# A change to a kernel

A Trainium2 kernel in raw Bass. Each change is traced through the code before it is run; then its result is given, and at the end why.

## The inputs

From the reference program:

~~~python
D_MODEL = 1024
BATCH = 1
SEQ = 256
DEPTH = 2
HEAD_DIM = 64
ROPE_THETA = 10000.0
LN_EPS = 1e-5
A_HEADS = 8
IDX_HEADS = 8
IDX_DIM = 32
DSA_TOPK = 256
DSA_QBLOCK = 128
B_HEADS = 8
B_GROUPS = ((128, 1), (512, 4), (2048, 16))
B_QBLOCK = 128
C_HEADS = 8
MOBA_BLOCK = 256
MOBA_TOPK = 3
MOBA_QCHUNK = 32
N_EXPERTS = 64
N_GROUPS = 8
TOPK_GROUPS = 4
TOP_K = 8
EXPERT_DIM = 256
SHARED_DIM = 256
ROUTED_SCALE = 2.5
ALPHA = (2 * DEPTH) ** 0.25
BETA = (8 * DEPTH) ** -0.25
IN_WIDTHS = (A_HEADS * HEAD_DIM, HEAD_DIM, HEAD_DIM, IDX_HEADS * IDX_DIM, IDX_DIM, IDX_HEADS,
             B_HEADS * HEAD_DIM, B_HEADS * HEAD_DIM, B_HEADS * HEAD_DIM,
             C_HEADS * HEAD_DIM, C_HEADS * HEAD_DIM, C_HEADS * HEAD_DIM,
             D_MODEL, D_MODEL, D_MODEL)
IN_WIDTH = sum(IN_WIDTHS)
kernel_name = 'hybrid_dsa_dilated_moba_moe_block'
F32 = jnp.float32
_drawn_inputs = setup_inputs
def setup_inputs(seed: int = 0) -> dict:
    key = jax.random.key(seed)
    ks = jax.random.split(key, 24)
    D, L = D_MODEL, DEPTH
    nrm = lambda k, shape, s: jax.random.normal(k, shape, F32) * s
    return {
        'x': nrm(ks[0], (BATCH, SEQ, D), 1.0),
        'c': nrm(ks[1], (BATCH, D), 1.0),
        'ada_w': nrm(ks[2], (L, D, 6 * D), 0.1 * D ** -0.5),
        'ada_b': nrm(ks[3], (L, 6 * D), 0.01),
        'w_in': nrm(ks[4], (L, D, IN_WIDTH), D ** -0.5),
        'ik_norm_g': 1.0 + nrm(ks[5], (L, IDX_DIM), 0.02),
        'ik_norm_b': nrm(ks[6], (L, IDX_DIM), 0.02),
        'w_br_a': nrm(ks[7], (L, A_HEADS * HEAD_DIM, D), (A_HEADS * HEAD_DIM) ** -0.5),
        'w_br_b': nrm(ks[8], (L, B_HEADS * HEAD_DIM, D), (B_HEADS * HEAD_DIM) ** -0.5),
        'w_br_c': nrm(ks[9], (L, C_HEADS * HEAD_DIM, D), (C_HEADS * HEAD_DIM) ** -0.5),
        'w_out': nrm(ks[10], (L, D, D), BETA * D ** -0.5),
        'ln1_g': 1.0 + nrm(ks[11], (L, D), 0.02),
        'ln1_b': nrm(ks[12], (L, D), 0.02),
        'w_router': nrm(ks[13], (L, D, N_EXPERTS), D ** -0.5),
        'router_bias': nrm(ks[14], (L, N_EXPERTS), 0.01),
        'w_gate': nrm(ks[15], (L, N_EXPERTS, D, EXPERT_DIM), D ** -0.5),
        'w_up': nrm(ks[16], (L, N_EXPERTS, D, EXPERT_DIM), D ** -0.5),
        'w_down': nrm(ks[17], (L, N_EXPERTS, EXPERT_DIM, D), BETA * EXPERT_DIM ** -0.5),
        'ws_gate': nrm(ks[18], (L, D, SHARED_DIM), D ** -0.5),
        'ws_up': nrm(ks[19], (L, D, SHARED_DIM), D ** -0.5),
        'ws_down': nrm(ks[20], (L, SHARED_DIM, D), BETA * SHARED_DIM ** -0.5),
        'ln2_g': 1.0 + nrm(ks[21], (L, D), 0.02),
        'ln2_b': nrm(ks[22], (L, D), 0.02),
    }
def setup_inputs(seed=0):
    import zlib
    import numpy as np
    out = dict(_drawn_inputs(seed))
    spreads = {}
    factors = {}
    for name, (base, spread) in spreads.items():
        noise = np.random.default_rng([zlib.crc32(name.encode()), seed]).standard_normal(out[name].shape)
        drawn = base * np.exp(spread * noise) if base else spread * noise
        out[name] = __import__('jax').numpy.asarray(drawn.astype(out[name].dtype))
    for name, factor in factors.items():
        out[name] = (out[name] * factor).astype(out[name].dtype)
    return out
~~~

## The kernel

This version passes the check below. Parts that the changes do not touch are left out, as marked.

~~~python
from contextlib import ExitStack
import concourse.bass as bass
from concourse import mybir
F32 = mybir.dt.float32
F32R = mybir.dt.float32r
ALU = mybir.AluOpType
ACT = mybir.ActivationFunctionType
AX = mybir.AxisListType
P = 128
NEG = -1.0e30
SELECTED = -5.0e29
LIMIT = 64
def build(nc, x, cT, ada_w, adaT_b, ada_b, w_in, ik_gb, w_br_a, w_br_b, w_br_c, w_out, ln_gb,
          w_router, router_bias, w_gate, w_up, w_down, ws_gate, ws_up, ws_down,
          ident_c, perm_c, rope_c, ropei_tok_c, mask_c, lnT_c, before_c, slot_c, out):
    L, D, WIN = w_in.shape
    S = x.shape[0]
    E, F = w_gate.shape[1], w_gate.shape[3]
    DH, IH, ID = 64, 8, 32
    KD = D // P
    KF = F // P
    NT = S // P
    SC = 512
    HC = 3 * 8
    TOPK_ROUNDS = 64 // 8
    ALPHA = float((2 * L) ** 0.25)
    EPS = 1e-5
    SCALE = float(DH) ** -0.5
    KEYS = [P * (t + 1) for t in range(NT)]
    KOFF = [0, P]
    KALL = sum(KEYS)
# ... lines 32 to 49 stand in the diff
                  (l, "ln", 1), (l, "scratch", 0)]
    UNITS, UNIT = 6, KD * F
    ONE_UNIT = ("br", "ln", "router", "sh_d", "scratch")
    N_DMAS = {"sh_gu": 2, "ln": 2, "scratch": 0}
    start, landed, before_in = {}, {}, {}
    owner, count, pos = [None] * UNITS, [0] * UNITS, 0
    for it in items:
        size = 1 if it[1] in ONE_UNIT else 2
# ... lines 58 to 65 left out
    WIN_AT = {"qa": A_Q, "small": A_SMALL, "qb": B_Q, "kb": B_K, "vb": B_V, "qc": C_Q, "kc": C_K, "vc": C_V}
    NROPE, NTOK, NIDX, NGB = 23, 6, NT * IH, 3 * KD
    CAP = 64
    NP = E // 2
    with ExitStack() as ctx:
        def sb(name, shape, dt=F32):
            return ctx.enter_context(nc.sbuf_tensor(name, shape, dt))
        def sem(name):
            return ctx.enter_context(nc.semaphore(name))
        pb = ctx.enter_context(nc.psum_tensor("pb", [P, 8, 512], F32))
        ring = sb("ring", [P, UNITS * UNIT])
        experts = sb("experts", [P, 2, 2, 3, KD * F])
        xs = sb("xs", [P, NT, D])
        with ExitStack() as shared:
# ... lines 80 to 82 left out
            acc = fp32("acc", [P, 2, SC])
            yacc = fp32("yacc", [P, NT, D])
# ... lines 85 to 88 left out
        y_half = sb("y_half", [P, 2, D], F32R)
# ... lines 90 to 99 left out
        g_bc = sb("g_bc", [P, 2, D])
        modT = sb("modT", [P, L, 4, KD])
        adaT_bias = sb("adaT_bias", [P, L, 4, KD])
        ikgb = sb("ikgb", [P, L, 2, ID])
        rbias = sb("rbias", [P, L, E])
        lnT = sb("lnT", [P, L, 2, 2, KD])
        turnT = sb("turnT", [P, 2, KD])
        silu_c = sb("silu_c", [P, 3, KD])
# ... lines 108 to 116 left out
        before = sb("before", [P, P])
# ... lines 118 to 121 left out
        lend = experts[:, 1].rearrange("p e m n -> p (e m n)")
        at = [0]
        def part(*shape):
# ... lines 125 to 127 left out
            a = lend[:, at[0]:at[0] + n]
            at[0] += n
            assert at[0] <= 2 * 3 * KD * F
# ... lines 131 to 135 left out
        qT = [part(4, S) for _ in range(3)]
        kT = [part(1, S), part(4, S), part(4, S)]
        v_a = part(NT, DH)
        v_b = part(NT, 512)
        v_c = part(NT, 512)
        oT = [part(4, S) for _ in range(3)]
        qiT = part(2, S)
        kiT = part(S)
# ... lines 144 to 148 left out
        pT = part(2, KALL)
        raw = eh[:].rearrange("p (a n) -> p a n", a=2)
        ropetmp = hbuf[:, 512:1024].rearrange("p (a n) -> p a n", a=2)
        hT = hbuf[:, 0:KF * S].rearrange("p (k n) -> p k n", k=KF)
        ki_rows = sb("ki_rows", [P, NT, ID + IH])
        ki_tmp = sb("ki_tmp", [P, NT, ID])
        ki_prod = sb("ki_prod", [P, 4, NT, ID // 2])
        ki_done = sb("ki_done", [P, 1])
        wi = sb("wi", [P, NT, IH])
        mv = sb("mv", [P, NT, 2])
        ve = small[:, 2:4]
# ... lines 160 to 166 stand in the diff
            (before[:], before_c), (slots[:], slot_c),
            (ikgb[:].rearrange("p l a i -> p (l a i)"), ik_gb.rearrange("l a i -> (l a i)").partition_broadcast(P)),
            (rbias[:].rearrange("p l e -> p (l e)"), router_bias.rearrange("l e -> (l e)").partition_broadcast(P)),
        ]
        N_CONSTS = len(CONST_LOADS)
        consts_landed = sem("consts_landed")
        c_landed = sem("c_landed")
        ring_landed = [sem(f"ring_landed{u}") for u in range(UNITS)]
        gu_landed = [sem(f"gu_landed{i}") for i in range(2)]
        wd_landed = [sem(f"wd_landed{i}") for i in range(2)]
# ... lines 177 to 182 stand in the diff
        acc_ready = sem("acc_ready")
        mod_done = sem("mod_done")
        mod_read = sem("mod_read")
        xT_done = sem("xT_done")
        uT_lo = sem("uT_lo")
        uT_hi = sem("uT_hi")
        turnT_ready = sem("turnT_ready")
        xn_ready = sem("xn_ready")
# ... lines 191 to 227 left out
        def per_layer(name):
            return [sem(f"{name}{l}") for l in range(L)]
# ... lines 230 to 243 left out
        class Chain:
            def __init__(self, eng, s):
                self.eng, self.s, self.n, self.turn = eng, s, 0, 0
            def __call__(self, ins):
                ins.then_inc(self.s, 1)
                self.n += 1
                self.eng.wait_ge(self.s, self.turn + self.n)
# ... lines 251 to 256 stand in the diff
            a = ring_ap(l, ("scratch", 0))
            return (a[:, 0:D].rearrange("p (k s) -> p k s", k=KD),
                    a[:, D:D + F],
                    a[:, D + F:D + 2 * F],
                    a[:, D + 2 * F:D + 3 * F].rearrange("p (k s) -> p k s", k=KF),
                    weigh)
        block = ctx.enter_context(nc.Block())
        @block.sync
        def _(sp):
            def used(item):
                l, kind, j = item
                rope_at = {"qa": 4, "qb": 11, "kb": 15, "qc": 19, "kc": 23}
                tok_at = {"small": 2, "vb": 4, "vc": 6}
                if kind == "ada":
                    sp.wait_ge(acc_ready, ada_order.index((l, j)) + 1)
                elif kind in rope_at:
                    sp.wait_ge(proj_done, NROPE * l + rope_at[kind])
                elif kind in tok_at:
                    sp.wait_ge(tok_done, NTOK * l + tok_at[kind])
                elif kind in ("gate", "br"):
                    sp.wait_ge(gb_done, NGB * l + 4 * (j + 1))
                elif kind == "wout":
                    sp.wait_ge(y_done, 4 * l + 3 + j)
                elif kind == "ln":
                    sp.wait_ge(norm_done, 2 * l + j + 1)
                elif kind == "sh_gu":
                    sp.wait_ge(sh_gu_done, l + 1)
                elif kind == "router":
                    sp.wait_ge(router_done, l + 1)
                elif kind == "sh_d":
                    sp.wait_ge(sh_down, l + 1)
                else:
                    sp.wait_ge(norm_done, 2 * l + 2)
            def load_item(item):
# ... lines 291 to 293 left out
                for it in sorted(before_in[item], key=items.index):
                    used(it)
                dst, s = ring_ap(l, (kind, j)), ring_landed[start[item]]
                if kind == "ada":
                    sp.dma_start(dst.rearrange("p (k c) -> p k c", k=KD),
                                 ada_w[l, :, j * SC:(j + 1) * SC].rearrange("(p k) c -> p k c", k=KD)).then_inc(s, 16)
                elif kind in WIN_AT or kind == "gate":
                    c0 = WIN_AT[kind] if kind in WIN_AT else G_A + j * SC
                    w = SMALL if kind == "small" else SC
                    sp.dma_start(dst.rearrange("p (k c) -> p k c", k=KD)[:, :, 0:w],
                                 w_in[l, :, c0:c0 + w].rearrange("(p k) c -> p k c", k=KD)).then_inc(s, 16)
                elif kind == "br":
                    w, c0 = (w_br_a, w_br_b, w_br_c)[j // 2], (j % 2) * SC
                    sp.dma_start(dst.rearrange("p (b c) -> p b c", b=4),
                                 w[l, :, c0:c0 + SC].rearrange("(b p) c -> p b c", p=P)).then_inc(s, 16)
                elif kind == "wout":
                    sp.dma_start(dst.rearrange("p (k c) -> p k c", k=KD),
                                 w_out[l, :, j * SC:(j + 1) * SC].rearrange("(k p) c -> p k c", p=P)).then_inc(s, 16)
                elif kind == "ln":
                    for m in range(2):
                        sp.dma_start(dst[:, m * D:(m + 1) * D], ln_gb[l, j, m].partition_broadcast(P)).then_inc(s, 16)
                elif kind == "sh_gu":
                    for m, w in enumerate((ws_gate, ws_up)):
                        sp.dma_start(dst[:, m * UNIT:(m + 1) * UNIT], w[l].rearrange("(p k) c -> p (k c)", k=KD)).then_inc(s, 16)
                elif kind == "sh_d":
                    sp.dma_start(dst, ws_down[l].rearrange("(p k) c -> p (k c)", k=KF)).then_inc(s, 16)
                else:
                    sp.dma_start(dst[:, 0:KD * E], w_router[l].rearrange("(p k) c -> p (k c)", k=KD)).then_inc(s, 16)
            def load_pair(l, slot, e0, used=None):
                if used is not None:
                    sp.wait_ge(gu_free, used)
                for m, w in enumerate((w_gate, w_up)):
                    sp.dma_start(experts[:, slot, :, m, :],
                                 w[l, bass.ds(e0, 2)].rearrange("e (p k) c -> p e (k c)", k=KD)).then_inc(gu_landed[slot], 16)
                if used is not None:
                    sp.wait_ge(wd_free, used)
                sp.dma_start(experts[:, slot, :, 2, :],
                             w_down[l, bass.ds(e0, 2)].rearrange("e (p k) c -> p e (k c)", k=KF)).then_inc(wd_landed[slot], 16)
            EARLY = 2
            at = 0
            for l in range(L):
# ... lines 335 to 342 stand in the diff
                load_pair(l, 1, 2)
                if l < L - 1:
                    for _ in range(EARLY):
                        load_item(items[at])
                        at += 1
                with sp.Fori(1, NP // 2) as i:
                    for slot in range(2):
                        load_pair(l, slot, i * 4 + 2 * slot, i * 2 + (NP * l + slot - 1))
            sp.wait_ge(norm_done, 2 * L)
            sp.dma_start(out.rearrange("(t p) d -> p t d", p=P), xs[:]).then_inc(out_stored, 16)
            sp.wait_ge(out_stored, 16)
        @block.gpsimd
        def _(pool):
# ... lines 356 to 361 left out
            for l in range(L):
                if l:
                    pool.wait_ge(norm_done, 2 * l)
                for m, piece in enumerate((2, 5)):
                    pool.dma_start(g_bc[:, m, :], ada_b[l, piece * D:(piece + 1) * D].partition_broadcast(P))\
                        .then_inc(gbias_landed, 16)
                rstd(5 * l + 1, None)
                for i in range(HC):
                    pool.wait_ge(den_ready, HC * l + i + 1)
                    for t in range(NT):
                        a = lg[:, i % 4, KOFF[t]:KOFF[t] + KEYS[t]]
                        ins = nc.gpsimd.tensor_scalar(a, a, rden[:, i % 4, t:t + 1], 1.0, ALU.mult, ALU.mult)
# ... lines 374 to 377 left out
        def _(pe):
# ... lines 379 to 392 left out
            def modulation(l, j):
                a = ada_order.index((l, j))
                pe.wait_ge(acc_ready, a + 1)
                if j // 2 in (2, 5):
                    ins = mm(pb[:, 6, :], ones[:], acc[:, a % 2, :], start=True, stop=True)
                else:
                    q = (0, 1, None, 2, 3)[j // 2]
                    h = 64 * (j % 2)
                    for k in range(KD):
                        ins = mm(pb[h:h + 64, 7, q * KD + k:q * KD + k + 1], acc[:, a % 2, k::KD], ones[:, 0:1],
                                 start=True, stop=True)
                ins.then_inc(mod_done, 1)
# ... lines 405 to 410 left out
            def projections(l):
                r = turned_upto = 0
                for n, (name, blocks) in enumerate(zip(GROUPS, BLOCKS)):
                    mods = list(ada_with[l][n])
                    wait_item(pe, l, (name, 0))
                    w = ring_ap(l, (name, 0)).rearrange("p (k c) -> p k c", k=KD)
# ... lines 417 to 431 left out
                    if name in ("small", "vb", "vc"):
                        g = ("small", "vb", "vc").index(name)
                        for t in range(NT):
                            if g:
                                pe.wait_ge(tok_read, NTOK * l + 2 * (g - 1) + t + 1)
                                pe.wait_ge(relu_ready, NIDX * (l + 1))
                            lhs = lambda k: uT[:, k, t * P:(t + 1) * P]
                            if g == 0:
                                contract(pb[:, 4 + t, 0:DH], lhs, lambda k: w[:, k, DH:2 * DH], KD)
                                ins = contract(pb[:, 4 + t, DH:DH + ID + IH], lhs, lambda k: w[:, k, 384:384 + ID + IH], KD)
                            else:
                                ins = contract(pb[:, 4 + t, :], lhs, lambda k: w[:, k, :], KD)
                            ins.then_inc(tok_done, 1)
# ... lines 445 to 451 stand in the diff
                    if name == "qb":
                        rotate_half(r - 1, l)
                        turned_upto = r
                        indexer(l)
            def indexer(l):
                pe.wait_ge(ki_ready, l + 1)
                for t in range(NT):
                    ins = nc.tensor.transpose(pb[:, 7, S + t * P:S + (t + 1) * P], ki_tok[:, t * P:(t + 1) * P], ident[:])
# ... lines 460 to 510 left out
            def branches(l):
                pe.wait_ge(o_read, HC // 2 * (l + 1))
                for j in range(NGB):
                    br, k, n = j // KD, j % KD, j // 4
                    if j % 4 == 0:
                        wait_item(pe, l, ("gate", n))
                        wait_item(pe, l, ("br", n))
                        wg = ring_ap(l, ("gate", n)).rearrange("p (k c) -> p k c", k=KD)
                        wb = ring_ap(l, ("br", n)).rearrange("p (b c) -> p b c", b=4)
                    if j >= 2:
                        pe.wait_ge(merged_done, NGB * l + j - 1)
# ... lines 522 to 530 stand in the diff
                    for half in range(2):
                        w = ring_ap(l, ("wout", half)).rearrange("p (k c) -> p k c", k=KD)
                        contract(pb[:, 4 + 2 * half + t, :], lambda k: mergedT[:, k, t * P:(t + 1) * P],
                                 lambda k: w[:, k, :], KD).then_inc(y_done, 1)
            def router(l):
                wait_item(pe, l, ("router", 0))
                w = ring_ap(l, ("router", 0))[:, 0:KD * E].rearrange("p (k c) -> p k c", k=KD)
                pe.wait_ge(uT_lo, 2 * l + 2)
# ... lines 539 to 547 left out
            def down(wd, done):
# ... lines 549 to 552 left out
                ins.then_inc(done, 1)
# ... lines 554 to 561 left out
            def shared_down(l):
                pe.wait_ge(sh_h, l + 1)
                wait_item(pe, l, ("sh_d", 0))
                down(ring_ap(l, ("sh_d", 0)).rearrange("p (k c) -> p k c", k=KF), sh_down)
            def all_tokens(l):
                shared_down(l)
                with pe.Fori(0, E // 4) as i:
                    for e in range(4):
                        slot = e // 2
                        w = experts[:, slot, e % 2]
# ... lines 572 to 580 left out
            def compact(l):
# ... lines 582 to 589 left out
                xg, _, h_tok, hgT, weigh = scratch(l)
# ... lines 591 to 599 left out
                def up(n, slot, landed):
                    pe.wait_ge(xg0_ready[l], n)
                    pe.wait_ge(gu_landed[slot], landed)
                    for k in range(KD):
                        if k == 4:
                            pe.wait_ge(xg1_ready[l], n)
                        for e in range(2):
                            ins = mm(pb[64 * e:64 * e + 64, 2, :], xg[:, k, CAP * e:CAP * (e + 1)],
                                     experts[:, slot, e, 0:2, k * F:(k + 1) * F], start=(k == 0), stop=(k == KD - 1))
                    ins.then_inc(gu_free, 1)
# ... lines 610 to 619 left out
                def scatter(n, parity, last=False):
                    pe.wait_ge(unchoose_ready[l], n)
                    for half in range(2):
                        pe.wait_ge(y_ready[l], n * 2 - 1 + half)
                        for t in range(NT):
                            for part in range(2):
                                ins = mm(pb[:, 4 + 2 * half + t, :], unchoose[:, parity, t * P:(t + 1) * P],
                                         y_half[:, part, half * 512:(half + 1) * 512], start=False, stop=True,
# ... lines 628 to 630 left out
                def down_pair(n, slot, landed, bank_read):
                    pe.wait_ge(hgT_ready[l], n)
                    pe.wait_ge(wd_landed[slot], landed)
                    for half in range(2):
                        pe.wait_ge((xg0_ready, xg1_ready)[half][l], bank_read)
                        for k in range(KF):
                            for e in range(2):
                                ins = mm(pb[64 * e:64 * e + 64, half, :], hgT[:, k, CAP * e:CAP * (e + 1)],
                                         experts[:, slot, e, 2, k * D + half * 512:k * D + (half + 1) * 512],
                                         start=(k == 0), stop=(k == KF - 1))
                        ins.then_inc(wd_free if half else y0_done[l], 1)
                GU0, WD0 = 32 * (NP // 2) * l, 16 * (NP // 2) * l
# ... lines 643 to 656 left out
                with pe.Fori(0, (NP - 4) // 2) as i:
                    step(i, 1)
                    step(i, 2)
                for p in range(NP - 3, NP):
                    step(p // 2, p % 2, last=(p == NP - 1))
                scatter(NP, (NP - 1) % 2, last=True)
            for l in range(L):
                pe.wait_ge(consts_landed, 16 * N_CONSTS)
                pe.wait_ge(ones_ready, 1)
                if l == 0:
                    for j in range(4):
                        modulation(0, j)
# ... lines 669 to 676 left out
                router(l)
                wait_item(pe, l, ("sh_gu", 0))
                w = ring_ap(l, ("sh_gu", 0)).rearrange("p (q k c) -> p q k c", q=2, k=KD)
# ... lines 680 to 689 left out
        def _(act):
            def cp(dst, src):
                return nc.scalar.copy(dst, src)
            act.dma_start(silu_c[:, 0, :], cT).then_inc(c_landed, 16)
# ... lines 694 to 696 left out
            nc.scalar.activation(silu_c[:, 1, :], silu_c[:, 0, :], ACT.Exp, scale=-1.0).then_inc(silu_exp, 1)
# ... lines 698 to 732 left out
                for t in range(NT):
                    a = lg[:, i % 4, KOFF[t]:KOFF[t] + KEYS[t]]
                    ins = nc.scalar.activation(a, a, ACT.Exp, bias=negmax[:, i % 4, t:t + 1],
                                               accum_out=esum[:, i % 4, t:t + 1])
                ins.then_inc(exp_done, 1)
            def probs_out(l, i):
                act.wait_ge(pt_done, HC * l + i + 1)
# ... lines 740 to 745 stand in the diff
                cp(oT[br][:, hp % 4, :], pb[:, 4 + hp % 2, 0:S]).then_inc(o_read, 1)
            def all_tokens(l):
                with act.Fori(0, E // 4) as i:
                    for e in range(4):
                        act.wait_ge(a_gu[l], i * 4 + (e + 1))
                        if e % 2:
                            act.sem_inc(gu_free, 1)
                        nc.scalar.activation(eh[:], pb[:, 0, :], ACT.Exp, scale=-1.0).then_inc(a_exp[l], 1)
                        if e % 2:
                            act.wait_ge(a_down[l], i * 4 + (e + 1))
                            act.sem_inc(wd_free, 1)
            def compact(l):
                xg, sig, _, hgT, _ = scratch(l)
# ... lines 759 to 765 left out
                def step(i, q, last=False):
                    n = i * 2 + (q + 1)
                    act.wait_ge(gu_free, i * 2 + (NP * l + q + 1))
# ... lines 769 to 773 left out
                    for half in range(2):
                        act.wait_ge(*((wd_free, i * 2 + (NP * l + q + 1)) if half else (y0_done[l], n)))
# ... lines 776 to 781 left out
                with act.Fori(0, (NP - 4) // 2) as i:
                    step(i, 1)
                    step(i, 2)
                for p in range(NP - 3, NP):
                    step(p // 2, p % 2, last=(p == NP - 1))
            for l in range(L):
                modulate_hi(2 * l)
                r = 0
                for blocks, tok in zip(BLOCKS, (None, 0, None, None, 1, None, None, 2)):
                    for _ in range(blocks):
                        rotary(l, r)
                        r += 1
                    if tok is not None:
# ... lines 795 to 800 stand in the diff
                    if 2 <= i < HC + 2:
                        probs_out(l, i - 2)
                    if i >= 4 and i % 2 == 0:
                        heads_out(l, (i - 4) // 2)
                for j in range(NGB):
                    act.wait_ge(gb_done, NGB * l + j + 1)
# ... lines 807 to 812 stand in the diff
                                     scale=-1.0).then_inc(er_ready, 1)
                act.wait_ge(sh_gu_done, l + 1)
                nc.scalar.activation(eh[:], pb[:, 0, :], ACT.Exp, scale=-1.0).then_inc(sh_exp, 1)
                act.wait_ge(flag_ready, l + 1)
                crowded = act.value_load(flag[0:1, 0:1], min_val=0, max_val=1)
                with act.If(crowded > 0):
                    all_tokens(l)
                with act.Else():
                    compact(l)
        @block.vector
        def _(dve):
            v = nc.vector
            link = Chain(dve, dve_chain)
            v.memset(ones[:], 1.0).then_inc(ones_ready, 1)
            dve.wait_ge(silu_exp, 1)
            link(v.tensor_scalar(silu_c[:, 1, :], silu_c[:, 1, :], 1.0, None, ALU.add))
            link(v.reciprocal(silu_c[:, 2, :], silu_c[:, 1, :]))
            link(v.tensor_tensor(silu_c[:, 1, :], silu_c[:, 0, :], silu_c[:, 2, :], ALU.mult))
            def mod_evacuate(l, j):
                dve.wait_ge(mod_done, ada_order.index((l, j)) + 1)
                piece, half = j // 2, j % 2
                if piece in (2, 5):
                    q = (piece - 2) // 3
                    if j == 4:
                        dve.wait_ge(gbias_landed, 32 * (l + 1))
                    a = g_bc[:, q, half * SC:(half + 1) * SC]
                    v.scalar_tensor_tensor(a, pb[:, 6, :], 1.0, a, ALU.add, ALU.add).then_inc(mod_read, 1)
                else:
                    q = (0, 1, None, 2, 3)[piece]
# ... lines 842 to 862 stand in the diff
                    ins = v.tensor_scalar(uT[:, k, :], pb[:, k // 2, (k % 2) * S:(k % 2 + 1) * S], turnT[:, 0, k:k + 1],
                                          turnT[:, 1, k:k + 1], ALU.mult, ALU.add)
                ins.then_inc(uT_lo, 1)
            def prepare_turn(n):
                if n:
                    dve.wait_ge(uT_hi, n)
                m = modT[:, n // 2, 2 * (n % 2):2 * (n % 2) + 2, :]
                if n == 0:
                    v.tensor_copy(turnT[:, 0, :], m[:, 1, :])
                    link(v.tensor_copy(turnT[:, 1, :], m[:, 0, :]))
                else:
                    g = lnT[:, (n - 1) // 2, (n - 1) % 2]
                    v.tensor_tensor(turnT[:, 0, :], g[:, 0, :], m[:, 1, :], ALU.mult)
                    link(v.tensor_tensor(turnT[:, 1, :], g[:, 1, :], m[:, 1, :], ALU.mult))
                    link(v.tensor_tensor(turnT[:, 1, :], turnT[:, 1, :], m[:, 0, :], ALU.add))
# ... lines 878 to 881 left out
            def rotary(l, r):
# ... lines 883 to 886 left out
                v.tensor_tensor(ropetmp[:, 0, :], raw[:, r % 2, :], rope[:, q, :], ALU.mult)
                dve.wait_ge(perm_done, NROPE * l + r + 1)
                link(v.tensor_tensor(ropetmp[:, 1, :], pb[:, 2 + r % 2, 0:S], rope[:, q + 1, :], ALU.mult))
                v.tensor_tensor(ROPE_DST[r], ropetmp[:, 0, :], ropetmp[:, 1, :], ALU.add).then_inc(rope_done, 1)
            def indexer_keys(l):
# ... lines 892 to 898 left out
                v.tensor_scalar(ve, mv[:, :, 1], EPS, None, ALU.add).then_inc(var_ready, 1)
                dve.wait_ge(rstd_ready, 5 * l + 1)
                kn = ki_tmp
                for t in range(NT):
                    ins = v.tensor_scalar(kn[:, t, :], ki_rows[:, t, 0:ID], mv[:, t, 0:1], small[:, 4 + t:5 + t],
                                          ALU.subtract, ALU.mult)
                link(ins)
                for t in range(NT):
                    ins = v.tensor_tensor(kn[:, t, :], kn[:, t, :], ikgb[:, l, 0, :], ALU.mult)
                link(ins)
                for t in range(NT):
                    ins = v.tensor_tensor(kn[:, t, :], kn[:, t, :], ikgb[:, l, 1, :], ALU.add)
# ... lines 911 to 913 left out
                v.tensor_tensor(ki_prod[:, 0], x1, ropei_tok[:, 0], ALU.mult)
                v.tensor_tensor(ki_prod[:, 1], x2, ropei_tok[:, 1], ALU.mult)
                v.tensor_tensor(ki_prod[:, 2], x2, ropei_tok[:, 0], ALU.mult)
                link(v.tensor_tensor(ki_prod[:, 3], x1, ropei_tok[:, 1], ALU.mult))
                dst = ki_tok[:, 0:NT * P].rearrange("p (t c i) -> p t c i", t=NT, c=4)
                for c in range(4):
                    v.tensor_tensor(dst[:, :, c, 0:H], ki_prod[:, 0], ki_prod[:, 1], ALU.subtract)
                    ins = v.tensor_tensor(dst[:, :, c, H:ID], ki_prod[:, 2], ki_prod[:, 3], ALU.add)
                link(v.tensor_scalar(wi[:], ki_rows[:, :, ID:ID + IH], float(IH) ** -0.5, None, ALU.mult))
                ins = v.tensor_copy(ki_done[:], wi[:, 0, 0:1])
                ins.then_inc(ki_ready, 1)
            def indexer(l):
                i = 0
                for t in range(NT):
                    o = slice(KOFF[t], KOFF[t] + KEYS[t])
                    for h in range(IH):
                        dve.wait_ge(relu_ready, NIDX * l + i + 1)
                        other = masks[:, CAUSAL, o] if h == 0 else score[:, o]
                        v.scalar_tensor_tensor(score[:, o], relu[:, i % 2, 0:KEYS[t]], wi[:, t, h:h + 1], other,
                                               ALU.mult, ALU.add).then_inc(score_used, 1)
# ... lines 934 to 944 left out
            def indexed_mask():
                link(v.tensor_scalar(masks[:, INDEXED, :], score, SELECTED, NEG, ALU.is_ge, ALU.mult))
                link(v.tensor_tensor(masks[:, INDEXED, :], masks[:, INDEXED, :], masks[:, CAUSAL, :], ALU.add))
            MASK_OF = (DILATED, CAUSAL, INDEXED)
            def logits(l, i):
# ... lines 950 to 952 left out
                link(v.scalar_tensor_tensor(lg[:, i % 4, :], pb[:, i % 2, 0:KALL], SCALE, masks[:, MASK_OF[i // 8], :],
                                            ALU.mult, ALU.add))
# ... lines 955 to 961 left out
            def sigmoid_den(a, link=link):
                link(v.tensor_scalar(a, a, 1.0, None, ALU.add))
                link(v.reciprocal(a, a))
            def merge(l):
                for j in range(NGB):
                    dve.wait_ge(eg_ready, NGB * l + j + 1)
                    a = sg[:, j % 2, :]
                    m = mergedT[:, j % KD, :]
                    if j < KD:
                        v.tensor_tensor(m, a, pb[:, 2 + j % 2, 0:S], ALU.mult).then_inc(merged_done, 1)
# ... lines 972 to 977 stand in the diff
                for t in range(NT):
                    for half in range(2):
                        o = slice(half * 512, half * 512 + 512)
                        if weighted:
                            gy = yacc[:, t, o]
                        else:
                            dve.wait_ge(y_done, 4 * (n // 2) + 2 * t + half + 1)
                            gy = acc[:, half, :]
                            link(v.tensor_tensor(gy, pb[:, 4 + 2 * half + t, :], g_bc[:, n % 2, o], ALU.mult))
                        link(v.scalar_tensor_tensor(xs[:, t, o], xs[:, t, o], ALPHA, gy, ALU.mult, ALU.add))
                        link(v.bn_stats(stats[:, 2 * t + half, :], xs[:, t, o]))
                    link(v.bn_aggr(mv[:, t, :], stats[:, 2 * t:2 * t + 2, :]))
                    v.tensor_scalar(ve[:, t:t + 1], mv[:, t, 1:2], EPS, None, ALU.add).then_inc(var_ready, 1)
                    dve.wait_ge(rstd_ready, 5 * (n // 2) + 2 + 2 * (n % 2) + t)
                    v.tensor_scalar(xs[:, t, :], xs[:, t, :], mv[:, t, 0:1], rs[:, t:t + 1], ALU.subtract, ALU.mult)\
                        .then_inc(xn_ready, 1)
                dve.wait_ge(xn_ready, 2 * n + 2)
            def affine(n):
                wait_item(dve, n // 2, ("ln", n % 2))
                if n < 2 * L - 1:
                    dve.wait_ge(xT_done, KD // 2 * (n + 2))
                ln_bc = ring_ap(n // 2, ("ln", n % 2)).rearrange("p (m d) -> p m d", m=2)
                for m, op in enumerate((ALU.mult, ALU.add)):
# ... lines 1001 to 1006 left out
            def route(l):
# ... lines 1008 to 1010 left out
                for t in range(NT):
                    ins = v.tensor_tensor(biased[:, t, :], sc[:, t, :], rbias[:, l, :], ALU.add)
# ... lines 1013 to 1019 left out
                link(v.tensor_tensor(gs[:, 0], top8[:, :, :, 0], top8[:, :, :, 1], ALU.add))
# ... lines 1021 to 1027 left out
                link(v.tensor_scalar(gs[:, 2], gs[:, 2], SELECTED, NEG, ALU.is_ge, ALU.mult))
                for g in range(G):
                    for t in range(NT):
                        ins = v.tensor_scalar(gm[:, t, g * G:(g + 1) * G], biased[:, t, g * G:(g + 1) * G],
                                              gs[:, 2, t, g:g + 1], None, ALU.add)
# ... lines 1033 to 1042 left out
                link(v.tensor_tensor(w, sel, sc, ALU.mult))
                link(v.tensor_reduce(gsum[:, 0, :], w, AX.X, ALU.add))
                link(v.reciprocal(gsum[:, 1, :], gsum[:, 0, :]))
                for t in range(NT):
                    ins = v.tensor_scalar(gates[:, t, :], w[:, t, :], gsum[:, 1, t:t + 1], 2.5, ALU.mult, ALU.mult)
                link(ins)
            def ffn_h(link, done):
                a = eh[:]
                sigmoid_den(a, link)
                link(v.tensor_tensor(a, a, pb[:, 0, :], ALU.mult))
                v.tensor_tensor(hT.rearrange("p k n -> p (k n)"), a, pb[:, 1, :], ALU.mult).then_inc(done, 1)
            def crowding(l):
                sel = rt[:, 4]
                dve.wait_ge(placed, l + 1)
                link(v.scalar_tensor_tensor(place[:], pb[:, 3, 0:2 * E].rearrange("p (t e) -> p t e", t=NT), 1.0, sel,
                                            ALU.add, ALU.mult))
                v.tensor_scalar(place[:], place[:], -1.0, None, ALU.add)
# ... lines 1060 to 1064 left out
            def all_tokens(l):
# ... lines 1066 to 1071 left out
                with dve.Fori(0, E // 4) as i:
                    for e in range(4):
# ... lines 1074 to 1078 left out
                        for t, half in PARTS:
                            a = yacc[:, t, half * 512:(half + 1) * 512]
                            ins = v.scalar_tensor_tensor(a, pb[:, 4 + 2 * half + t, :], column(gates, t, i * 4 + e), a,
                                                         ALU.mult, ALU.add)
# ... lines 1083 to 1085 left out
                for t, half in PARTS:
                    o = slice(half * 512, half * 512 + 512)
                    ins = v.tensor_tensor(yacc[:, t, o], yacc[:, t, o], g_bc[:, 1, o], ALU.mult)
                ins.then_inc(yg_ready, 1)
            def compact(l):
                link = Chain(dve, c_chain[l])
                xg, sig, h_tok, _, weigh = scratch(l)
# ... lines 1093 to 1105 left out
                def weights(e0, read):
                    if read is not None:
                        dve.wait_ge(turned[l], read)
                    for t in range(NT):
                        for e in range(2):
                            ins = v.tensor_scalar(weigh[:, t, CAP * e:CAP * (e + 1)], slots[:], column(place, t, e0 + e),
                                                  column(gates, t, e0 + e), ALU.is_equal, ALU.mult)
# ... lines 1113 to 1116 left out
                def step(i, q, turn=0):
# ... lines 1118 to 1120 left out
                    link(v.tensor_tensor(sig, sig, pb[:, 2, 0:F], ALU.mult))
                    v.tensor_tensor(h_tok, sig, pb[:, 2, F:2 * F], ALU.mult).then_inc(h_tok_ready[l], 1)
                    if turn < NP - 1:
                        gathered(n + 1)
                    if turn < NP - 2:
                        choice(e0 + 4, None)
                    dve.wait_ge(hgT_ready[l], n)
                    v.tensor_reduce(gate_of[:], pb[:, 3, F:2 * F], AX.X, ALU.add)
                    v.tensor_scalar(unchoose[:, q % 2, :], pb[:, 3, F:2 * F], 0.0, None, ALU.is_gt).then_inc(unchoose_ready[l], 1)
                    if turn < NP - 1:
                        weights(e0 + 2, n)
                    for half in range(2):
                        dve.wait_ge(y_hi[l], i * 4 + (2 * q + half + 1))
                        o = slice(half * 512, (half + 1) * 512)
                        v.scalar_tensor_tensor(y_half[:, 1, o], pb[:, half, :], gate_of[:, 0:1], y_half[:, 0, o].bitcast(F32),
                                               ALU.mult, ALU.subtract).then_inc(y_ready[l], 1)
# ... lines 1137 to 1142 left out
                with dve.Fori(0, (NP - 4) // 2) as i:
# ... lines 1144 to 1147 left out
                link.turn, link.n = 0, n0 * (NP - 3)
                for p in range(NP - 3, NP):
                    step(p // 2, p % 2, turn=p)
                dve.wait_ge(scattered[l], 1)
                for t, half in PARTS:
                    o = slice(half * 512, half * 512 + 512)
                    ins = v.tensor_tensor(yacc[:, t, o], pb[:, 4 + 2 * half + t, :], g_bc[:, 1, o], ALU.mult)
                ins.then_inc(yg_ready, 1)
            for l in range(L):
                if l == 0:
                    for j in range(4):
                        modulation(0, j)
                    for j in (2, 3):
                        mod_evacuate(0, j)
                    dve.wait_ge(mod_read, 4)
# ... lines 1163 to 1167 left out
                for n, blocks in enumerate(BLOCKS):
                    for b in range(max(blocks, 1)):
# ... lines 1170 to 1172 left out
                        if b == 0:
                            for a in ada_with[l][n]:
                                modulation(*a)
                        if r > 11 and blocks and rounds < TOPK_ROUNDS:
                            top_round(rounds)
                            rounds += 1
                    if GROUPS[n] == "small":
                        indexer_keys(l)
# ... lines 1181 to 1197 stand in the diff
                if l < L - 1:
                    prepare_turn(2 * l + 2)
                route(l)
                crowding(l)
                dve.wait_ge(sh_exp, l + 1)
                ffn_h(link, sh_h)
                dve.wait_ge(sh_h, l + 1)
                crowded = dve.value_load(flag[0:1, 0:1], min_val=0, max_val=1)
# ... lines 1206 to 1211 left out
            affine(2 * L - 1)
# ... lines 1213 to 1247 left out
def kernel(**inputs):
# ... lines 1249 to 1252 left out
    g = {n: _np.asarray(a) for n, a in inputs.items()}
    L, D, KD = g["w_in"].shape[0], g["w_in"].shape[1], 8
    c = constants(g["x"].shape[1])
    ada_b = g["ada_b"].reshape(L, 6, 128, KD)
    ln_gb = _np.stack([_np.stack([g["ln1_g"], g["ln1_b"]], 1), _np.stack([g["ln2_g"], g["ln2_b"]], 1)], 1)
    arrays = {
        "x": g["x"][0], "cT": g["c"].reshape(128, KD), "ada_w": g["ada_w"],
# ... lines 1260 to 1267 left out
        "lnT_c": _np.ascontiguousarray(ln_gb.reshape(L, 2, 2, 128, KD).transpose(3, 0, 1, 2, 4)),
# ... lines 1269 to 1272 left out
    for name, a in arrays.items():
        a = _np.ascontiguousarray(a)
        given[f"in_{name}"] = a
        args.append(nc.dram_tensor(f"in_{name}", a.shape, _mybir.dt.from_np(a.dtype), kind="ExternalInput").ap())
    args.append(nc.dram_tensor("out_0", g["x"].shape[1:], F32, kind="ExternalOutput").ap())
# ... lines 1278 to 1280 left out
~~~

## The check

Each version is built for the chip and then run in the instruction-level simulator with its race detector on. The run must end, and the outputs must be finite and agree with the reference within bounds. A version can fail by a data race, a semaphore race, a deadlock, NaN or inf, wrong values, a read of memory that it has not written, or a refusal by the build. The simulator fills memory that was never written with NaN and refuses most reads of bytes that still belong to an earlier tile. The race detector takes semaphore waits and drains, with what follows from them, as order. Queue order serves between TensorE's matmuls and transposes, except in the row-tile case below; on another engine it does not order a compute instruction's write after an earlier compute instruction's read, whatever the distance. It also counts as data races, when nothing orders them, two engines on one PSUM bank and 32-partition quadrant, reads included; two matmuls from different row tiles of one tiling mode into one bank and quadrant; and two Pool instructions in which different Q7 cores both read or both write the same 16 partitions, the cores being counted from each operand's start partition. A wait on an engine's compute instruction covers its earlier compute instructions. Most reads of SBUF or PSUM bytes last written under another tensor's name are refused, padding included.

## Change 1, to the kernel above

~~~diff
--- before.py
+++ after.py
@@ -32,18 +32,18 @@
     A_Q, A_SMALL, B_Q, B_K, B_V, C_Q, C_K, C_V, G_A = 0, 512, 936, 1448, 1960, 2472, 2984, 3496, 4008
     SMALL = B_Q - A_SMALL
     assert WIN == G_A + 3 * D and D == 1024 and NT == 2 and F == 256
-    N_ADA = 6 * D // SC
     GROUPS = ("qa", "small", "qb", "kb", "vb", "qc", "kc", "vc")
     BLOCKS = (4, 3, 4, 4, 0, 4, 4, 0)
-    ADA_WITH = (((0, 4),), ((0, 6),), ((0, 5),), ((0, 7),), ((0, 8), (1, 1), (1, 0)), ((0, 10),), ((0, 9),),
-                ((0, 11), (1, 2), (1, 3)))
-    ada_with = [[[(l + d, j) for d, j in g if l + d < L] for g in ADA_WITH] for l in range(L)]
-    ada_order = [(0, j) for j in range(4)] + [a for layer in ada_with for g in layer for a in g]
+    NEXT_ADA = {"kb": 0, "vb": 1, "qc": 2, "vc": 3}
+    OWN_ADA = (4, 6, 5, 7, 10, 8, 11, 9)
+    EVERY = 3 * KD // len(OWN_ADA)
+    ada_with = [[[(l + 1, NEXT_ADA[n])] if n in NEXT_ADA and l + 1 < L else [] for n in GROUPS] for l in range(L)]
+    own_ada = [[(l, j) for j in OWN_ADA] for l in range(L)]
+    ada_order = [(0, j) for j in range(4)] + [a for l in range(L) for g in ada_with[l] + [own_ada[l]] for a in g]
     items = [(0, "ada", j) for j in range(4)]
     for l in range(L):
         for n, name in enumerate(GROUPS):
-            a = [(m, "ada", j) for m, j in ada_with[l][n]]
-            items += a[:1] + [(l, name, 0)] + a[1:]
+            items += [(m, "ada", j) for m, j in ada_with[l][n]] + [(l, name, 0)]
         for n in range(6):
             items += [(l, "gate", n), (l, "br", n)]
         items += [(l, "wout", 0), (l, "wout", 1), (l, "ln", 0), (l, "router", 0), (l, "sh_gu", 0), (l, "sh_d", 0),
@@ -160,7 +160,6 @@
         rs = small[:, 4:6]
         gscore = sb("gscore", [P, 3, NT, 8])
         gsum = sb("gsum", [P, 2, NT])
-        tmp_y = acc
         CONST_LOADS = [
             (xs[:], x.rearrange("(t p) d -> p t d", p=P)), (ident[:], ident_c), (perm[:], perm_c), (lnT[:], lnT_c),
             (rope[:], rope_c), (ropei_tok[:], ropei_tok_c), (masks[:, 0:2, :], mask_c), (adaT_bias[:], adaT_b),
@@ -177,6 +176,7 @@
         gu_free = sem("gu_free")
         wd_free = sem("wd_free")
         gbias_landed = sem("gbias_landed")
+        ada_landed = [sem(f"ada_landed{i}") for i in range(3)]
         silu_exp = sem("silu_exp")
         silu_den = sem("silu_den")
         ones_ready = sem("ones_ready")
@@ -251,6 +251,10 @@
         def ring_ap(l, item):
             o = start[(l,) + item] * UNIT
             return ring[:, o:o + UNIT * (1 if item[0] in ONE_UNIT else 2)]
+        def ada_buffer(l, m):
+            n = len(OWN_ADA) * l + m
+            a = experts[:, 0].rearrange("p e m n -> p (e m n)")[:, (n % 3) * KD * SC:(n % 3 + 1) * KD * SC]
+            return a.rearrange("p (k c) -> p k c", k=KD), ada_landed[n % 3], 16 * (n // 3 + 1)
         def wait_item(eng, l, item):
             eng.wait_ge(ring_landed[start[(l,) + item]], landed[(l,) + item])
         def scratch(l):
@@ -335,8 +339,9 @@
                 end = items.index((l, "scratch", 0))
                 while at < end:
                     load_item(items[at])
-                    if items[at] == (l, "kc", 0):
-                        load_pair(l, 0, 0, NP * l if l else None)
+                    if items[at] == (l, "router", 0):
+                        sp.wait_ge(acc_ready, ada_order.index(own_ada[l][-1]) + 1)
+                        load_pair(l, 0, 0)
                     at += 1
                 at += 1
                 sp.wait_ge(y_done, 4 * (l + 1))
@@ -445,7 +450,7 @@
                             if turned_upto < r:
                                 rotate_half(r - 1, l)
                                 turned_upto = r
-                            if g and t == 0:
+                            if mods and g and t == 0:
                                 modulation(*mods.pop(0))
                     for a in mods:
                         modulation(*a)
@@ -522,9 +527,12 @@
                     c = slice((k % 4) * P, (k % 4 + 1) * P)
                     contract(pb[:, 2 + j % 2, 0:S], lambda b: wb[:, b, c], lambda b: oT[br][:, b, :], 4)
                     contract(pb[:, j % 2, 0:S], lambda q: wg[:, q, c], lambda q: uT[:, q, :], KD).then_inc(gb_done, 1)
+                    if j >= EVERY + 1 and (j - EVERY - 1) % EVERY == 0:
+                        modulation(*own_ada[l][(j - EVERY - 1) // EVERY])
+                modulation(*own_ada[l][-1])
             def mix_out(l):
                 pe.wait_ge(merged_done, NGB * (l + 1))
-                pe.wait_ge(mod_read, len(ada_order) if l == L - 1 else N_ADA * (l + 1) + 4)
+                pe.wait_ge(mod_read, ada_order.index(own_ada[l][-1]) + 1)
                 for half in range(2):
                     wait_item(pe, l, ("wout", half))
                 for t in range(NT):
@@ -740,6 +748,15 @@
                 if i >= 2:
                     act.wait_ge(pv_done, HC * l + i - 1)
                 cp(pT[:, i % 2, :], pb[:, 2 + i % 2, 0:KALL]).then_inc(pt_ready, 1)
+            def load_ada(l, m):
+                if m >= 3:
+                    act.wait_ge(acc_ready, ada_order.index(own_ada[l][m - 3]) + 1)
+                elif l:
+                    act.wait_ge(gu_free, NP * l)
+                    act.wait_ge(wd_free, NP * l)
+                a, s, _ = ada_buffer(l, m)
+                j = OWN_ADA[m]
+                act.dma_start(a, ada_w[l, :, j * SC:(j + 1) * SC].rearrange("(p k) c -> p k c", k=KD)).then_inc(s, 16)
             def heads_out(l, hp):
                 act.wait_ge(pv_done, HC * l + 2 * hp + 2)
                 br = (1, 2, 0)[hp // 4]
@@ -795,6 +812,8 @@
                         token_rows(l, tok)
                     if r == 11 and tok is None:
                         indexer(l)
+                for m in range(3):
+                    load_ada(l, m)
                 for i in range(HC + 3):
                     if i < HC:
                         soft(l, i)
@@ -807,6 +826,8 @@
                     if j >= 2:
                         act.wait_ge(merged_done, NGB * l + j - 1)
                     nc.scalar.activation(sg[:, j % 2, :], pb[:, j % 2, 0:S], ACT.Sigmoid).then_inc(eg_ready, 1)
+                    if j % EVERY == 0 and 3 <= j // EVERY + 2 < len(OWN_ADA):
+                        load_ada(l, j // EVERY + 2)
                 modulate_hi(2 * l + 1)
                 act.wait_ge(router_done, l + 1)
                 nc.scalar.activation(rt[:, 0, :, :], pb[:, 2, 0:NT * E].rearrange("p (t e) -> p t e", t=NT), ACT.Exp,
@@ -842,21 +863,33 @@
                     h = slice(64 * half, 64 * half + 64)
                     v.scalar_tensor_tensor(modT[h, l, q, :], pb[h, 7, q * KD:(q + 1) * KD], float(q % 2),
                                            adaT_bias[h, l, q, :], ALU.add, ALU.add).then_inc(mod_read, 1)
-            def modulation(l, j):
+            def modulation_part(l, j, chunks):
                 n = ada_order.index((l, j))
-                if n >= 2:
-                    mod_evacuate(*ada_order[n - 2])
-                wait_item(dve, l, ("ada", j))
-                w = ring_ap(l, ("ada", j)).rearrange("p (k c) -> p k c", k=KD)
+                if (l, j) in own_ada[l]:
+                    w, landed_sem, value = ada_buffer(l, OWN_ADA.index(j))
+                else:
+                    w = ring_ap(l, ("ada", j)).rearrange("p (k c) -> p k c", k=KD)
                 a = acc[:, n % 2, :]
-                link(v.tensor_scalar(a, w[:, 0, :], silu_c[:, 1, 0:1], None, ALU.mult))
-                for k in range(1, KD):
-                    ins = v.scalar_tensor_tensor(a, w[:, k, :], silu_c[:, 1, k:k + 1], a, ALU.mult, ALU.add)
+                if chunks[0] == 0:
+                    if n >= 2 and n not in (4, 5):
+                        mod_evacuate(*ada_order[n - 2])
+                    if (l, j) in own_ada[l]:
+                        dve.wait_ge(landed_sem, value)
+                    else:
+                        wait_item(dve, l, ("ada", j))
+                for k in chunks:
+                    if k == 0:
+                        ins = v.tensor_scalar(a, w[:, 0, :], silu_c[:, 1, 0:1], None, ALU.mult)
+                    else:
+                        ins = v.scalar_tensor_tensor(a, w[:, k, :], silu_c[:, 1, k:k + 1], a, ALU.mult, ALU.add)
                     if k < KD - 1:
                         link(ins)
-                if n >= 2:
-                    dve.wait_ge(mod_read, n - 1)
-                ins.then_inc(acc_ready, 1)
+                if chunks[-1] == KD - 1:
+                    if n >= 2:
+                        dve.wait_ge(mod_read, n - 1)
+                    ins.then_inc(acc_ready, 1)
+            def modulation(l, j):
+                modulation_part(l, j, range(KD))
             def modulate(n):
                 for k in range(KD // 2):
                     dve.wait_ge(xT_done, KD // 2 * n + k // 2 + 1)
@@ -972,6 +1005,11 @@
                     else:
                         link(v.tensor_tensor(a, a, pb[:, 2 + j % 2, 0:S], ALU.mult))
                         v.tensor_tensor(m, m, a, ALU.add).then_inc(merged_done, 1)
+                    part = j % EVERY * 3
+                    modulation_part(*own_ada[l][j // EVERY], range(part, min(part + 3, KD)))
+                for a in own_ada[l][-2:]:
+                    mod_evacuate(*a)
+                dve.wait_ge(mod_read, ada_order.index(own_ada[l][-1]) + 1)
                 dve.wait_ge(merged_done, NGB * (l + 1))
             PARTS = [(t, half) for half in range(2) for t in range(NT)]
             def norm(n, weighted=False):
@@ -1181,17 +1219,13 @@
                     if GROUPS[n] == "qb":
                         indexer(l)
                 indexed_mask()
-                done = ada_order.index(ada_with[l][-1][-1]) + 1
-                for a in ada_order[done - 2:done]:
-                    mod_evacuate(*a)
-                dve.wait_ge(mod_read, done)
                 for i in range(HC + 1):
                     if i < HC:
                         logits(l, i)
                     if i:
                         normalise(l, i - 1)
+                merge(l)
                 prepare_turn(2 * l + 1)
-                merge(l)
                 norm(2 * l)
                 modulate(2 * l + 1)
                 affine(2 * l)
~~~

### Trace

1. The hunks, in order.
- Tables: `ADA_WITH`, `N_ADA` go; `NEXT_ADA`, `OWN_ADA`, `EVERY = 24 // 8 = 3`, `own_ada`, `ada_order` and `items` come.
- `tmp_y` goes.
- Semaphores `ada_landed0..2` come.
- `ada_buffer` views `experts[:, 0]` as three buffers.
- SP: `load_pair(l, 0, 0)` moves to the router item, behind `acc_ready`.
- PE: guards `mods`; `branches` calls `modulation(*own_ada...)` on banks 6 and 7; `mix_out` gets a new `mod_read` bound.
- ACT: `load_ada`, called before attention and in the branch loop.
- DVE: `modulation_part` with chunk lists; `merge` runs three chunks per j, then evacuates two; the evacuation before attention goes; `prepare_turn(2l+1)` moves after `merge`.

2. The new order by hand, L = 2. Indices 0..3 are (0,0)..(0,3). For l = 0, the groups kb, vb, qc, vc give 4..7 = (1,0),(1,1),(1,2),(1,3). `own_ada[0]` gives 8..15 = (0,4),(0,6),(0,5),(0,7),(0,10),(0,8),(0,11),(0,9). For l = 1 `ada_with` is empty, so `own_ada[1]` gives 16..23 in the same j order. The total is 24.

3. Do the buffers fit? 3 * KD * SC = 12288 floats; `experts[:, 0]` holds 2 * 3 * 2048 = 12288. They fit exactly. Attention's lent memory is `experts[:, 1]`, so it is disjoint.

4. Is reuse of the three buffers ordered? Load m >= 3 waits for `acc_ready` of m-3, which used the same slot n % 3. For l = 1, m = 0..2 waits for `gu_free` and `wd_free` at 32, so slot 0's experts have been used. The landing value 16 * (n//3 + 1) at n = 8 is 48 on semaphore 2, after n = 2 and n = 5: three DMAs, one in flight at a time. `load_pair(l, 0, 0)` waits for the last own `acc_ready`, after DVE has read every buffer. This closes.

5. Can the branch loop deadlock? DVE runs own[0] over j = 0, 1, 2 (chunks 0-2, 3-5, 6-7), so `acc_ready` reaches 9 at j = 2. PE issues own[0] at j = 4, after `gb_done`. DVE's j = 6 evacuates index 8 and needs `mod_done` 9, which PE gave at j = 4. ACT's `load_ada(l, 3)` at j = 3 needs `acc_ready` 9, already produced. In the middle, DVE's j = 15 starts n = 13 and evacuates n = 11, whose PE modulation is at j = 13. Last, PE's j = 22 issues own[6], done by DVE at j = 20; DVE's j = 21 evacuates own[5], issued at PE j = 19; the final own[7] follows `gb_done` of j = 23. No cycle appears.

6. Does `acc` get overwritten under PE? Chunk 0 of n first evacuates n-2, waiting for its `mod_done`, so PE has read that half of `acc`. For n = 4, 5 the skipped evacuations were done by `for j in (2, 3): mod_evacuate(0, j)`. In `norm`, `acc` is rewritten only after both last evacuations. This closes.

7. The skip needs its reason checked: `if n >= 2 and n not in (4, 5)`. Indices 2 and 3 are evacuated explicitly, so n = 4, 5 must skip. Which other indices are evacuated explicitly? `merge` ends with `for a in own_ada[l][-2:]: mod_evacuate(*a)`; for l = 0 that is 14 = (0,11) and 15 = (0,9). Is either evacuated again? At layer 1, merge j = 0 calls `modulation_part(1, 4, range(0, 3))` with n = 16. 16 is not in (4, 5), so `mod_evacuate(*ada_order[14])` runs for (0,11) a second time; at j = 3, n = 17 repeats (0,9).

8. What does the repeat of (0,11) do? j = 11 gives piece 5, q = 1, half = 1. Its wait, `mod_done >= 15`, passed in layer 0. The instruction is `v.scalar_tensor_tensor(a, pb[:, 6, :], 1.0, a, ...)` with `a = g_bc[:, 1, 512:1024]`. It reads and writes `g_bc` in place, so it is not idempotent.

9. Who else writes that `g_bc` region? In layer 1 Pool does `pool.wait_ge(norm_done, 2 * l)` and then `pool.dma_start(g_bc[:, m, :], ...)` for m = 0, 1, `.then_inc(gbias_landed, 16)`. The printed DVE wait on this is `if j == 4: dve.wait_ge(gbias_landed, 32 * (l + 1))`. For the repeat j = 11, so no wait is taken. Evacuation of (1,4), which waits for 64, comes only at n = 18, merge j = 6. The Trainium skill's DMA page makes the full completion increment the evidence that data has landed; `norm_done` only orders the start of the DMA. Could another wait carry it? Later Pool work such as `den_ready` handling orders DVE after the DMA was issued, not after it landed. No printed wait in layer 1 before merge j = 0 names `gbias_landed`; lines 356 to 361, `rstd` among them, are left out. So the DMA's write and DVE's read and write of `g_bc[:, 1, 512:]` are unordered.

10. Do the values survive anyway? Bank 6 no longer holds (0,11): layer 0's `mix_out` writes bank 4 + 2*1 + 0 = 6, and the experts use it again. So `g_bc[:, 1, 512:]`, used by layer 1's final expert scaling, would receive a stale addend. That is wrong values behind the race. The repeat of (0,9) only overwrites layer 0's `modT`, whose consumer `prepare_turn(1)` has already run.

11. The repeats also shift `mod_read`. After n = 16 and 17 there are two extra increments, so layer 1's total is 26, while `mix_out` waits for `ada_order.index(own_ada[l][-1]) + 1` = 24. That value is met before the evacuations of (1,11) and (1,9). PE also waits for `merged_done` of all 24, but DVE reads banks 6 and 7 after the last merge increment. PE's wout writes to banks 6 and 7 can therefore overlap those reads: a second, later race, on PSUM banks.

12. Remaining places: indices 6 and 7, (1,2) and (1,3), now stay in bank 7 through attention until merge j = 0 and j = 3. PE's attention lines are left out, so nothing is claimed on that. `prepare_turn(1)` after `merge` reads pieces 3 and 4, whose last evacuation precedes it with a `mod_read` wait. This closes.

13. Weighing: layer 0 traces through cleanly where printed. In layer 1, the first own modulation repeats an evacuation into `g_bc` with no wait on the bias DMA. This is in the instruction stream on every schedule and is met before the `mix_out` overlap and before any output is compared. The wrong addend would otherwise fail the comparison. The forecast is a data race on `g_bc`, with wrong values as the alternative.

Verdict before the run: it fails with a data race (chance of passing: 3 in 100).

### Result

The version failed with a data race.

~~~text
RaceCondition: Single-core race (core 0)
READ(g_bc) without proper synchronization with prior op WRITE(g_bc) that updates gbias_landed to 64, but this READ only waited on gbias_landed >= 32. The prior op is SDMA packets on SWDGE queue 0 (qPoolDynamic) engines 0,1,2,3,4,5,6,7,8,9,10,11,12,13,14,15 (#3 on engine 0).
Prior Instruction I-367 :  PL DMACopy out=[dt.float32@g_bc_set+1024:[[2048, 128], [1, 1024]]] in=[dt.float32@in_ada_b_set+11264:[[0, 128], [1, 1024]]] queue=qPoolDynamic mode=Copy oob_is_err=True cce_op=AluOpType.bypass single_packet=False ant_dge_precooked=False  update:S[gbias_landed]+=16
Current Instruction I-7560 : DVE TensorScalarPtr wait:S[mod_done]>=15 out=[dt.float32@g_bc_set+1536:[[2048, 128], [1, 512]]] in=[dt.float32@pb_set+3072:[[4096, 128], [1, 512]], 1, dt.float32@g_bc_set+1536:[[2048, 128], [1, 512]]] op0=AluOpType.add reverse0=False op1=AluOpType.add reverse1=False apply_transpose=False is_tensor_scalar_addr=False is_scalar_tensor_tensor=True is_tensor_tensor_scan=False negate_second_output=False  update:S[mod_read]++1
~~~

## Trying a fix

Steps 7 to 9 found this. I-7560 is the repeated evacuation of (0,11), with `mod_done>=15` and `g_bc_set+1536`; I-367 is layer 1's bias DMA, bringing `gbias_landed` to 64, while DVE had waited for 32. The skip must cover every explicitly evacuated item, (0,9) included.

~~~diff
--- before.py
+++ after.py
@@ -872,5 +872,5 @@
                 a = acc[:, n % 2, :]
                 if chunks[0] == 0:
-                    if n >= 2 and n not in (4, 5):
+                    if n >= 2 and n not in (4, 5) and ada_order[n - 2] not in [b for o in own_ada for b in o[-2:]]:
                         mod_evacuate(*ada_order[n - 2])
                     if (l, j) in own_ada[l]:
~~~

Now n = 16 and 17 skip indices 14 and 15, so the first layer 1 evacuation into `g_bc` is (1,4) at n = 18, behind `gbias_landed` 64. `mod_read` stands at 16 after layer 0 and 24 after layer 1, so `mix_out` waits for the real last read. The waits for `n - 1` at n = 16 and 17 are already met. The remaining risk is layer 1's buffer reuse and left-out attention lines; both look ordered. Chance of passing: 88 in 100.

The patched version passed the check.

The passing run bears out the skip: the repeats at n = 16 and 17 are gone, and `mix_out` waits for the exact count, 24 in layer 1. The patch cures the fault and gives up no overlap and no part of the change. "both look ordered" rests partly on left-out attention lines; the pass supports it for the checker only. The patched version was not run on a chip.

## Why change 1 failed

The deciding rule comes from the message and the Trainium skill's DMA page: only the full completion count shows that data has landed. DVE's wait for that count stands under `if j == 4`, so an evacuation of another piece into `g_bc` is safe only after it.

Before the change, the two entries flushed ahead of attention in layer 0 were (1, 2) and (1, 3), which go to `modT`. A repeat there overwrote values already used and never touched `g_bc`.

A chip is likely harmed (not run). If the DMA has landed, the in-place instruction adds 1.0 and stale bank 6 data to the gate; otherwise the DMA's write can overlap that read and write.

The trace in hindsight. The forecast of a data race on `g_bc` was right. Steps 7 to 9 decided it, and they hold.

Step 11's second race, with `mod_read` reaching 26 against a wait for 24, follows from the code, but the failing run stopped before it. The patched version lacks it, since without repeats 24 is the exact count. Step 10's wrong addend was not observed either.

Step 12 left bank 7 during attention open because PE lines are left out; the patched version keeps that order, and its pass settles it for the checker. Step 9 noted that `rstd` is left out; the message shows that DVE had waited only for 32.

To carry over. When a change adds or moves an explicit flush of a software pipeline, or changes what it flushes, replay the generic delayed flush over every later index, and check each repeat for in-place updates, for waits tied to one index, and for semaphore counts that run ahead.
